# A change to a kernel

A Trainium2 kernel in raw Bass. Each change is traced through the code before it is run; then its result is given, and at the end why.

## The inputs

From the reference program:

~~~python
D_MODEL = 1024
BATCH = 1
SEQ = 512
DEPTH = 2
DEC_BATCH = 8
DEC_SEQ = 1
PAST_LEN = 1024
PAGE_SIZE = 128
N_MIXERS = 2
N_SWA_LAYERS = (DEPTH + 1) // 2
N_SSM_LAYERS = DEPTH // 2
HEAD_DIM = 64
N_HEADS = D_MODEL // HEAD_DIM
N_KV_HEADS = 4
GQA_GROUP = N_HEADS // N_KV_HEADS
WINDOW = 128
ATTN_BLOCK = WINDOW
CACHE_WIN = min(WINDOW, PAST_LEN)
PROMPT_WIN = min(WINDOW, SEQ)
SSM_GROUP = 16
N_SSM_GROUPS = D_MODEL // SSM_GROUP
SSM_STATE = 64
D_FF = 2816
CONV_W = 3
RMS_EPS = 1e-6
DT_MIN = 1e-3
DT_MAX = 1e-1
kernel_name = "swa_sink_s5_convffn_hybrid_step"
F32 = jnp.float32
~~~

The reference program's inputs, by name, type and shape:

~~~text
x_prompt: float32 [1, 512, 1024]
x_sample: float32 [8, 1, 1024]
cache_k: float32 [1, 8, 128, 4, 64]
cache_v: float32 [1, 8, 128, 4, 64]
state_ssm_re: float32 [1, 8, 64, 64]
state_ssm_im: float32 [1, 8, 64, 64]
state_conv: float32 [2, 8, 2, 5632]
norm_mix: float32 [2, 1024]
norm_ffn: float32 [2, 1024]
w_qkv: float32 [1, 1024, 1536]
w_o: float32 [1, 1024, 1024]
q_norm: float32 [1, 64]
k_norm: float32 [1, 64]
sinks: float32 [1, 16]
ssm_a_re: float32 [1, 64, 64]
ssm_a_im: float32 [1, 64, 64]
ssm_log_dt: float32 [1, 64]
ssm_b_re: float32 [1, 64, 64, 16]
ssm_b_im: float32 [1, 64, 64, 16]
ssm_c_re: float32 [1, 64, 16, 64]
ssm_c_im: float32 [1, 64, 16, 64]
ssm_d: float32 [1, 1024]
w_glu: float32 [1, 1024, 2048]
w_up: float32 [2, 1024, 5632]
conv_w: float32 [2, 3, 5632]
conv_b: float32 [2, 5632]
w_down: float32 [2, 2816, 1024]
~~~

## The kernel

This version passes the check below. Parts that the changes do not touch are left out, as marked.

~~~python
import math
from contextlib import ExitStack
import concourse.bass as bass
from concourse import mybir
ALU = mybir.AluOpType
ACT = mybir.ActivationFunctionType
AX = mybir.AxisListType
F32 = mybir.dt.float32
F32R = mybir.dt.float32r
BF16 = mybir.dt.bfloat16
P = 128
D, SEQ, NS = 1024, 512, 8
TOK = SEQ + NS
HALF = TOK // 2
KT = D // P
FF, F2 = 2816, 5632
NPAIR = FF // P // 2
HEADS, HD, KVH = 16, 64, 4
QK = (HEADS + KVH) // 2
NB = SEQ // P
GROUPS, GC, ST = 64, 16, 64
CH = 8
NC = SEQ // CH
GP = GROUPS // 2
JQ = 4
NJ = GP // JQ
# ... lines 27 to 45 left out
PREPARES = {"wo": 1, "dn01": 2, "glu": 3}
# ... lines 47 to 54 left out
def trunk_program(nc, i, o):
    with ExitStack() as ctx:
        sems = {}
        def sem(name):
            if name not in sems:
                sems[name] = ctx.enter_context(nc.semaphore(name))
            return sems[name]
        cur = [(nc.sbuf_base + 63) // 64 * 64]
        def place(name, cols, dt=F32, at=None):
            size = (cols * (2 if dt == BF16 else 4) + 31) // 32 * 32
            off = cur[0] if at is None else at
            if at is None:
                cur[0] += size
# ... lines 68 to 78 stand in the diff
        hid_lo, _ = place("hid_lo", NPAIR * TOK, F32R)
        op_hi, _ = place("op_hi", KT * TOK, F32R, at=D0)
        op_lo, _ = place("op_lo", KT * TOK, F32R, at=D0 + 4 * KT * TOK)
        D1 = cur[0]
        XW = NC + NS + 1
        UW = NC + 2 * NS
        YW = NC + NS
        cur[0] += 4 * (GROUPS * UW + 2 * GP * XW)
        qkvT, _ = place("qkvT", 12 * TOK, at=D1)
        vtok, _ = place("vtok", NB * 256, at=D1 + 48 * TOK)
        vc, _ = place("vc", NS * 256, at=D1 + 48 * TOK + 4096)
        kc, _ = place("kc", NS * 256, at=D0 + 8 * KT * TOK)
        new_rows, _ = place("new_rows", 512, at=D0 + 8 * KT * TOK + 8192)
        probs = [place(f"probs{b}", NB * 256, at=HX + 4096 * b)[0] for b in range(6)]
        probsT = [place(f"probsT{b}", 7 * P, at=HX + 24576 + 3584 * b)[0] for b in range(2)]
        mask, _ = place("mask", 256, at=HX + 31744)
        ksT, _ = place("ksT", NS * 2 * P, at=D0 + 25088)
        s_st, _ = place("s_st", P, at=D0 + 20864)
        s_pr, _ = place("s_pr", P, at=D0 + 21376)
        s_pT, _ = place("s_pT", P, at=D0 + 21888)
        q_new, _ = place("q_new", 8 * NS, at=HX + 32768)
        qn_sq, _ = place("qn_sq", 8 * NS, at=D0 + 22400)
        kp = [place("kp0", TOK, at=D0 + 8 * KT * TOK + 10240)[0]]
        k_rms = [place(f"k_rms{b}", TOK, at=D0 + 16384 + 2080 * b)[0] for b in range(2)]
        qn_rms, _ = place("qn_rms", 8 * NS, at=D0 + 20544)
        up_row = [place(f"up_row{b}", UCOL, at=D1 + 2112 * b)[0] for b in range(2)]
        conv = [place(f"conv{b}", TOK, at=D1 + 4224 + 2112 * b)[0] for b in range(2)]
        silu_g, _ = place("silu_g", TOK, at=D1 + 8448)
# ... lines 107 to 113 stand in the diff
        xst, _ = place("xst", GP * 2 * XW, at=D1 + 4 * GROUPS * UW)
        hg, _ = place("hg", KT * TOK, at=D1 + 4 * GROUPS * UW)
        z_hi, _ = place("z_hi", KT * TOK, F32R, at=D1)
        z_lo, _ = place("z_lo", KT * TOK, F32R, at=D1 + 4 * GROUPS * UW)
        glu_in = [place(f"glu_in{b}", TOK, at=D0 + 2112 * b)[0] for b in range(2)]
        glu_out, _ = place("glu_out", TOK, at=D0 + 4224)
        ones, _ = place("ones", P)
        head_mean, _ = place("head_mean", P)
        q_rms, _ = place("q_rms", 8 * 2 * NB)
        nq_rms, _ = place("nq_rms", 8 * 2 * NB)
        kq_gain, _ = place("kq_gain", 1)
        ident, _ = place("ident", P)
        ident16, _ = place("ident16", P, BF16)
        masks, _ = place("masks", 1024, BF16)
        gains, _ = place("gains", 4 * KT)
        qk_gain, _ = place("qk_gain", 2)
        dskip, _ = place("dskip", GROUPS)
        step_sel, _ = place("step_sel", CH)
        rstd_u, _ = place("rstd_u", UW)
        sink, _ = place("sink", HEADS)
        nsink, _ = place("nsink", HEADS)
        sink_row, _ = place("sink_row", 1)
        nsink_row, _ = place("nsink_row", 1)
        eps, _ = place("eps", 1)
        soft, _ = place("soft", 6 * 12)
        s_soft, _ = place("s_soft", 8)
# ... lines 140 to 142 left out
        rstd, _ = place("rstd", TOK)
        cw, _ = place("cw", 44 * 3)
        cb, _ = place("cb", 44)
        cbuf, _ = place("cbuf", 2 * 44 * NS)
        pre, _ = place("pre", 44 * NS)
        crow, _ = place("crow", 44 * 10)
        h0, _ = place("h0", 2 * GP * NS)
        ah0, _ = place("ah0", 2 * GP * NS)
        x_fin, _ = place("x_fin", 2 * GP)
        mag8, _ = place("mag8", GP)
        rec, REC = place("rec", JQ * 2 * P)
        ptmp, _ = place("ptmp", 2 * JQ * 64)
        bb, BB = place("bb", 2 * GP * GC)
        cc, CC = place("cc", 2 * GP * GC)
        NL = 9
        pw, _ = place("pw", NL * 2 * 2 * GP)
        ccd, _ = place("ccd", 4 * JQ * 2 * 2 * GC, at=BB)
        rsb = [sq[1], sqs]
        skip_d, _ = place("skip_d", GROUPS * GC, at=REC)
# ... lines 162 to 164 left out
        prm, _ = place("prm", 16 * GP, at=D0 + 8192)
        braw, _ = place("braw", 2 * GP * GC, at=D0)
        btmp, _ = place("btmp", 2 * GP * GC, at=D0 + 4096)
        assert cur[0] <= nc.sbuf_usable_end, (cur[0], nc.sbuf_usable_end)
        ps = ctx.enter_context(nc.psum_tensor("ps", [P, 8, 512], F32))
        def scratch(name, shape):
            return nc.dram_tensor(name, shape, F32).ap()
        g_scr = scratch("g_scr", (NJ, P, JQ * 2 * P))
        c_scr = scratch("c_scr", (NJ, P, JQ * 2 * P))
        e_scr = scratch("e_scr", (NJ, P, 2 * JQ * NC))
        h_scr = scratch("h_scr", (D, TOK))
# ... lines 176 to 200 left out
        def loop(eng, n, first, body):
            for k in range(first):
                body(k)
            with eng.Fori(first, n) as k:
                body(k)
# ... lines 206 to 211 stand in the diff
        def out_bank(j):
            return 6 if j < 3 else 6 + j % 2
        def lowest(blk):
            return P if blk == 0 else 0
# ... lines 216 to 220 left out
        def _(sp):
            def load_unit(stage, n):
                name, w, row, _, kt = INFO[stage]
                for b in range(2):
# ... lines 225 to 230 left out
                    src = i[w][bass.ds(at, 1)].rearrange("o p c -> (o p) c")
                    sp.dma_start(w_raw[b][:, 0:kt * P], src).then_inc(w_in[b], 16)
# ... lines 233 to 235 left out
            def store(dst, src):
                sp.dma_start(dst, src).then_inc(out_done, 16)
# ... lines 238 to 275 left out
                load_stage(s)
            def conv_out(layer):
# ... lines 278 to 297 stand in the diff
            for k in range(KT):
                if k % 2 == 0:
                    load_unit(*(("dn01", 2 + k // 2) if k < 4 else ("glu", k // 2 - 2)))
                sp.wait_ge(sem("h_done"), k + 1)
# ... lines 302 to 318 stand in the diff
                for t in range(CH):
# ... lines 320 to 327 stand in the diff
            store(o["x_fin"], x_fin[:])
            store(o["xs_new"], ah0[:])
# ... lines 330 to 340 left out
            sp.wait_ge(out_done, n_out[0])
        @block.gpsimd
# ... lines 343 to 353 stand in the diff
            for e in range(2):
                pool.dma_start(prm[64 * e:64 * e + 64, 2 * GP:3 * GP],
                               i["log_dt"][e:e + 1, :].to_broadcast([64, GP])).then_inc(prm_in, 16)
            for n, name in enumerate(("b_re", "b_im")):
                pool.dma_start(braw[:, n * GP * GC:(n + 1) * GP * GC], i[name]).then_inc(prm_in, 16)
            for n, name in enumerate(("c_re", "c_im")):
                pool.dma_start(cc[:, n * GP * GC:(n + 1) * GP * GC], i[name]).then_inc(prm_in, 16)
# ... lines 361 to 365 left out
            pool.dma_start(sink[:], i["sinks"].to_broadcast([P, HEADS])).then_inc(attn_in, 16)
            for n in range(NS):
                pool.dma_start(sink_row[n * HEADS:(n + 1) * HEADS, :], i["sink_col"]).then_inc(attn_in, 16)
# ... lines 369 to 372 left out
            def pre_rows():
# ... lines 374 to 376 left out
                for r, out in ((0, c3[:, 0]), (1, p3)):
                    after(pool.tensor_tensor(out, c3[:, r], w3[:, :, r:r + 1].to_broadcast([P, 44, NS]),
                                             ALU.mult))
                after(pool.tensor_tensor(p3, p3, c3[:, 0], ALU.add))
# ... lines 381 to 458 stand in the diff
                    pool.wait_ge(sem("resp_done"), j - 3)
                c4 = cc[:].rearrange("p (r q c) -> p q r c", r=2, q=GP)
# ... lines 461 to 467 left out
            pool.wait_ge(hid_ready, 2 * NPAIR)
            pool.wait_ge(crow_done, 44)
            u3 = u_in[:].rearrange("p (g c) -> p g c", g=GROUPS)
            pool.memset(u3[:, :, 0:NS], 0.0)
            pool.memset(u3[:, :, NS + NC:UW], 0.0).then_inc(sem("u_zeroed"), 1)
            pool.wait_ge(units_done, BASE["glu"] + 2)
            for h in range(2):
                pool.memset(toep[:, h * CH * 512:(h + 1) * CH * 512], 0.0).then_inc(sem("toep_zeroed"), 1)
                for j in (4 + 2 * h, 5 + 2 * h):
                    block_diagonals(j)
# ... lines 478 to 483 stand in the diff
                ins = pool.tensor_copy(x4[:, :, ri, 0:NS], h4[:, ri])
            ins.then_inc(sem("x_seeded"), 1)
# ... lines 486 to 502 stand in the diff
                                 x4[:, JQ * j:JQ * (j + 1), :, XW - 1:XW]).then_inc(sem("x_fin_done"), 1)
            pool.wait_ge(sem("conv_next_in"), 48)
            pre_rows()
        @block.scalar
        def _(act):
            def split(u, b, kt):
                act.wait_ge(w_in[b], 8 * (u - b) + 16)
                act.wait_ge(units_done, u + 1)
                act.activation(w_hi[b][:, 0:kt * P], w_raw[b][:, 0:kt * P], ACT.Copy).then_inc(hi_done, 1)
            def norm_in(n, k, b, slots=2):
# ... lines 513 to 515 left out
                if n in HX_NORM:
                    act.activation(tiles(hx_hi, k), tiles(x, k), ACT.Copy,
                                   scale=gains[:, bass.ds(n * KT + k, 1)]).then_inc(hx_hi_done, 1)
                if n == 2:
                    g = gains[:, bass.ds(n * KT + k, 1)]
                    act.activation(hg[:, bass.ds(k * TOK, SEQ)].rearrange("p (s c) -> p s c", s=CH),
# ... lines 522 to 527 stand in the diff
            def stage(name, work, last_k=None):
                n = INFO[name][3] // 2
# ... lines 530 to 532 left out
                def body(it, k):
                    for b in range(2):
                        u = BASE[name] + 2 * it + b
                        waits_norm = name in NORM_OF and isinstance(it, int) and it == 0 and b == 0
                        if waits_norm and name == "qkv":
                            norm_sd(0)
                        if k:
                            split(u + 2, b, k)
# ... lines 541 to 547 stand in the diff
                    with act.Fori(first, n - 1) as it:
                        body(it, kt)
# ... lines 550 to 565 left out
            def keys_turned(r):
                act.wait_ge(sem("ks_turned"), r + 1)
                act.activation(ksT[:, r * 1024:(r + 1) * 1024].rearrange("p (b t) -> p b t", t=P)[:, :, 1:P],
                               ps[:, 4:6, :].rearrange("p b (m t) -> p (b m) t", t=P)[:, :, 1:P],
                               ACT.Copy).then_inc(sem("ksT_done"), 1)
# ... lines 571 to 574 left out
            def prepare(it, b, u):
# ... lines 576 to 591 left out
                elif u >= 4:
                    tile_square(u, u - 2)
                    if u == 4:
                        act.wait_ge(sem("v_turned"), 1)
                        act.activation(vtok[:].rearrange("p (b c) -> p b c", b=2), ps[:, 6:8, :],
                                       ACT.Copy).then_inc(sem("vtok_done"), 1)
# ... lines 598 to 610 left out
            def attn_exp(a):
                act.wait_ge(sem("maxed"), a + 1)
                low, s, r = soft_of(a)
                for blk in range(NB):
                    v = probs[a % 6][:, blk * 256 + lowest(blk):blk * 256 + 256]
                    act.activation(v, v, ACT.Exp, bias=low[:, blk:blk + 1], scale=-1.0,
                                   accum_out=s[:, blk:blk + 1])
                act.activation(r, low, ACT.Exp, bias=sink[:, a_head(a):a_head(a) + 1]).then_inc(sem("exp_done"), 1)
            def attn_turn(a):
                act.wait_ge(sem("p_turned"), a + 1)
# ... lines 621 to 627 stand in the diff
            def sample_scores():
                act.wait_ge(sem("s_scored"), 1)
                act.activation(s_st[:].rearrange("p (m e g) -> p e m g", e=2, g=4),
                               ps[:, 6:8, 0:64].rearrange("p e (m g) -> p e m g", g=4),
                               ACT.Copy).then_inc(sem("s_st_done"), 1)
# ... lines 633 to 637 left out
            def sample_turn():
                act.wait_ge(sem("s_pturned"), 1)
                act.activation(s_pT[:], ps[:, 7, 2 * P:3 * P], ACT.Copy).then_inc(sem("s_pT_done"), 1)
            def sample_out():
                act.wait_ge(sem("s_out"), 1)
                act.activation(op_hi[:].rearrange("p (k t) -> p k t", k=KT)[:, :, SEQ:TOK],
                               ps[:, 7, 384:384 + NS * KT].rearrange("p (n k) -> p k n", n=NS),
                               ACT.Copy).then_inc(sem("o_hi"), 1)
# ... lines 646 to 649 left out
            for j in range(NPR):
# ... lines 651 to 656 left out
                    sample_turn()
                if j == 3:
# ... lines 659 to 664 stand in the diff
            def residual(n):
                def work(it, b, u):
# ... lines 667 to 669 left out
            def ffn(layer, half):
                tb = 44 * layer
                hb = (2 * layer + half) * NPAIR
                def hid_hi_of(it):
                    act.wait_ge(hid_prod, hb + it + 1)
                    act.activation(tiles(hid_hi, it), hid[:], ACT.Copy).then_inc(hid_hi_done, 1)
                def up(it, b, u):
                    t = 2 * it + b + 22 * half
                    act.wait_ge(evac, u + 3)
                    act.activation(crow[:, bass.ds(t * 10, 10)], up_row[b][:, UCOL - 10:UCOL],
                                   ACT.Copy).then_inc(crow_done, 1)
                    if not (hb == 0 and isinstance(it, int) and it == 0):
                        act.wait_ge(hid_prod, hb + it)
                    act.activation(conv[b][:], up_row[b][:, 2:UCOL], ACT.Identity,
                                   scale=cw[:, bass.ds(t * 3 + 2, 1)],
                                   bias=cb[:, bass.ds(t, 1)]).then_inc(conv_first, 1)
# ... lines 686 to 703 left out
            for j in range(NJ):
                act.wait_ge(sem("resp_done"), j + 1)
                act.activation(wst[:, j * 1024:j * 1024 + 512], ps[:, turn_bank(j), :],
# ... lines 707 to 712 stand in the diff
            for j in range(NJ + 1):
                if j >= 1:
# ... lines 715 to 718 left out
                    act.activation(z_hi[:, c0 + SEQ:c0 + TOK], ps[:, 6, 0:NS], ACT.Copy).then_inc(sem("z_hi"), 1)
# ... lines 720 to 741 left out
        def _(dve):
            dv = sem("dve_step")
            done = [0]
            def after(ins):
                done[0] += 1
                ins.then_inc(dv, 1)
                dve.wait_ge(dv, done[0])
            def split(u, b, kt):
                dve.wait_ge(hi_done, u + 1)
                dve.tensor_tensor(w_lo[b][:, 0:kt * P], w_raw[b][:, 0:kt * P],
                                  w_hi[b][:, 0:kt * P].bitcast(F32), ALU.subtract).then_inc(lo_done, 1)
            def norm_in(n, k, b, first=False):
# ... lines 754 to 756 left out
                else:
                    dve.wait_ge(sqs_done, n * KT + k)
                    dve.tensor_tensor(sqs[:], sqs[:], sq[b][:], ALU.add).then_inc(sqs_done, 1)
                if n in HX_NORM:
                    dve.wait_ge(hx_hi_done, HX_NORM[n] * KT + k + 1)
                    dve.scalar_tensor_tensor(tiles(hx_lo, k), tiles(x, k), gains[:, bass.ds(n * KT + k, 1)],
                                             tiles(hx_hi, k).bitcast(F32), ALU.mult,
                                             ALU.subtract).then_inc(hx_ready, 1)
            def norm_rstd(n):
                dve.wait_ge(sd_done, n + 1)
                dve.reciprocal(rstd[:], sq[0][:]).then_inc(rstd_done, 1)
                dve.wait_ge(rstd_done, n + 1)
            def stage(name, take, work=None):
# ... lines 770 to 787 left out
                first = n - 1 if name == "qkv" else 1 if name[:2] == "up" or name in PREPARES else 0
# ... lines 789 to 808 left out
            a_re, a_im, dt = pk[0], pk[1], pk[2]
            tt, ts, stt = dve.tensor_tensor, dve.tensor_scalar, dve.scalar_tensor_tensor
# ... lines 811 to 815 left out
            def cmul(out, a_r, a_i, src, n):
                s4 = src[:].rearrange("p (r q c) -> p r q c", r=2, q=GP)
                o4 = out[:].rearrange("p (r q c) -> p r q c", r=2, q=GP)
                t4 = btmp[:, 0:2 * GP * n].rearrange("p (r q c) -> p r q c", r=2, q=GP)
                tt(t4[:, 0], s4[:, 0], a_r, ALU.mult)
                after(tt(t4[:, 1], s4[:, 1], a_i, ALU.mult))
                after(tt(o4[:, 0], t4[:, 0], t4[:, 1], ALU.subtract))
                tt(t4[:, 0], s4[:, 1], a_r, ALU.mult)
                after(tt(t4[:, 1], s4[:, 0], a_i, ALU.mult))
                after(tt(o4[:, 1], t4[:, 0], t4[:, 1], ALU.add))
# ... lines 826 to 877 left out
            def key_norm(k):
# ... lines 879 to 882 left out
                stt(raw, raw, qk_gain[:, 1:2], k_rms[k][:], ALU.mult, ALU.mult).then_inc(sem("qk_normed"), 1)
# ... lines 884 to 925 left out
            def qkv(it, b, u):
# ... lines 927 to 948 left out
                        ins.then_inc(sem("first_taken"), 1)
            def weights(a):
# ... lines 951 to 963 stand in the diff
                   ALU.subtract).then_inc(op_ready, 1)
            def sample_max():
                dve.wait_ge(sem("s_turned"), 1)
                after(dve.tensor_reduce(s_soft[:, 0:1], ps[:, 7, P:2 * P], AX.X, ALU.max))
                ts(s_soft[:, 1:2], s_soft[:, 0:1], -SCALE, nsink_row[:], ALU.mult,
                   ALU.min).then_inc(sem("s_maxed"), 1)
            def sample_norm():
# ... lines 971 to 973 left out
                ts(s_pr[:], s_pr[:], s_soft[:, 5:6], None, ALU.mult).then_inc(sem("s_pr_done"), 1)
            def sample_out():
                dve.wait_ge(sem("o_hi"), 3)
                sc = ps[:, 7, 384:384 + NS * KT].rearrange("p (n k) -> p k n", n=NS)
                tt(op_lo[:].rearrange("p (k t) -> p k t", k=KT)[:, :, SEQ:TOK], sc,
                   op_hi[:].bitcast(F32).rearrange("p (k t) -> p k t", k=KT)[:, :, SEQ:TOK],
                   ALU.subtract).then_inc(op_ready, 1)
# ... lines 981 to 991 left out
            masked(1, 1)
            weights(1)
# ... lines 994 to 1000 stand in the diff
                    attn_out(j - 1)
# ... lines 1002 to 1014 left out
            def residual(name, n=None):
                def take(it, b, u):
                    m = 2 * it + b
                    dve.wait_ge(units_done, u + 3)
                    tt(halves(tiles(x, m)), acc(b), halves(tiles(x, m)), ALU.add).then_inc(evac, 1)
# ... lines 1020 to 1024 left out
            def ffn(layer, half):
# ... lines 1026 to 1033 left out
                def hid_lo_of(it):
                    dve.wait_ge(hid_hi_done, hb + it + 1)
                    dve.wait_ge(hid_prod, hb + it + 1)
                    tt(tiles(hid_lo, it), hid[:], tiles(hid_hi, it).bitcast(F32),
                       ALU.subtract).then_inc(hid_ready, 1)
                def take(it, b, u):
# ... lines 1040 to 1044 left out
                    tt(halves(up_row[b][:, 2:UCOL]), acc(b), halves(rstd[:]), ALU.mult).then_inc(evac, 1)
                def work(it, b, u):
# ... lines 1047 to 1051 left out
                    stt(c[:, 0:SEQ], up_row[b][:, 0:SEQ], cw[:, bass.ds(t * 3, 1)], c[:, 0:SEQ],
                        ALU.mult, ALU.add).then_inc(conv_part, 1)
                    tt(c[:, SEQ:TOK], c[:, SEQ:TOK], pre[:, bass.ds(t * NS, NS)], ALU.add)
                    dve.wait_ge(conv_part, n + 1)
                    stt(c[:, 0:SEQ], up_row[b][:, 1:1 + SEQ], cw[:, bass.ds(t * 3 + 1, 1)], c[:, 0:SEQ],
                        ALU.mult, ALU.add).then_inc(conv_done, 1)
# ... lines 1058 to 1067 left out
                hid_lo_of(NPAIR - 1)
                residual(f"dn{layer}{half}", 2 if (layer, half) == (0, 1) else None)
            residual("wo", 1)
            ffn(0, 0)
# ... lines 1072 to 1078 stand in the diff
                tt(v, v, rstd_u[:].rearrange("p (o c) -> p o c", o=1).to_broadcast([P, CH, UW]),
                   ALU.mult).then_inc(sem("u_ready"), 1)
            for j in range(NJ):
# ... lines 1082 to 1084 left out
                if j < 4:
                    dve.wait_ge(sd_done, 3)
                    q = slice(j * TOK // 4, (j + 1) * TOK // 4)
                    ins = dve.reciprocal(rstd[:, q], sq[0][:, q])
                    if j == 3:
                        ins.then_inc(rstd_done, 1)
                        dve.wait_ge(rstd_done, 3)
# ... lines 1092 to 1117 stand in the diff
                c0 = j * TOK
                in_steps = "p (c b s) -> p b s c"
                tt(z_lo[:, c0:c0 + SEQ].rearrange(in_steps, b=2, s=CH // 2), turned,
                   z_hi[:, c0:c0 + SEQ].bitcast(F32).rearrange(in_steps, b=2, s=CH // 2), ALU.subtract)
                tt(z_lo[:, c0 + SEQ:c0 + TOK], ps[:, 6, 0:NS],
                   z_hi[:, c0 + SEQ:c0 + TOK].bitcast(F32), ALU.subtract).then_inc(op_ready, 1)
            a4 = ah0[:].rearrange("p (r q n) -> p r q n", r=2, q=GP)
# ... lines 1125 to 1140 stand in the diff
                             a4[:, ri, JQ * j:JQ * (j + 1), :], ALU.add)
                ins.then_inc(sem("v_used"), 1)
                if j >= 2:
                    dve.wait_ge(sem("x_done"), j - 1)
                for ri in range(2):
                    for q in range(JQ):
                        at = (ri * JQ + q) * NC
                        ins = dve.tensor_tensor_scan(
                            zst[b][:, at:at + NC],
                            mag8[:, JQ * j + q:JQ * j + q + 1].to_broadcast([P, NC]),
# ... lines 1151 to 1156 stand in the diff
                z_part(j)
            def glu(it, b, u):
# ... lines 1159 to 1162 left out
                else:
                    dve.wait_ge(sem("tanh_done"), it + 1)
                    stt(glu_out[:], glu_in[1][:], 1.0, glu_in[0][:], ALU.add, ALU.mult).then_inc(evac, 1)
                    dve.wait_ge(evac, u + 3)
                    stt(tiles(x, it), glu_out[:], 0.5, tiles(x, it), ALU.mult, ALU.add).then_inc(sem("glu_done"), 1)
# ... lines 1168 to 1173 left out
        def _(pe):
# ... lines 1175 to 1332 left out
            def turn(a):
                pe.wait_ge(sem("p_done"), a + 1)
                if a % 2:
                    pe.wait_ge(sem("pT_even"), a // 2 + 1)
                elif a >= 2:
                    pe.wait_ge(sem("pT_odd"), a // 2)
# ... lines 1339 to 1344 left out
                ins.then_inc(sem("p_turned"), 1)
            def pv(j):
                p, g, _ = a_split(2 * j)
                pe.wait_ge(sem("pT_even"), j + 1)
                pe.wait_ge(sem("pT_odd"), j + 1)
# ... lines 1350 to 1359 left out
                ins.then_inc(sem("pv_done"), 1)
# ... lines 1361 to 1376 left out
            pe.wait_ge(sem("maxed"), HEADS)
# ... lines 1378 to 1382 left out
            for j in range(NJ):
                g4 = wst[:, j * 1024:(j + 1) * 1024].rearrange("p (q r n) -> p q r n", q=JQ, r=2)
                if j == 0:
                    pe.wait_ge(sem("g_in"), 16 * NJ)
# ... lines 1387 to 1394 left out
                for q in range(JQ):
                    gp = JQ * j + q
                    c0 = (gp % 16) * 2 * GC
                    for ri in range(2):
                        pe.matmul(ps[:, 6 + gp // 16, c0:c0 + 2 * GC], g4[:, q, ri, :],
                                  ccd_view(j)[:, q, ri], start=(ri == 0), stop=(ri == 1))
                    for ri in range(2):
                        m = 2 * q + ri
                        ins = pe.transpose(ps[:, turn_bank(j) + m // 4, (m % 4) * P:(m % 4) * P + P],
# ... lines 1404 to 1410 stand in the diff
                    gp = JQ * j + q
                    for ri in range(2):
# ... lines 1413 to 1419 left out
            def outputs(j):
                pe.wait_ge(sem(f"c_in{j % 2}"), 16 * (j // 2 + 1))
                pe.wait_ge(sem("x_done"), j + 1)
                if j == 0:
                    pe.wait_ge(sem("toep_in0"), 16 * CH)
                    pe.wait_ge(sem("x_seeded"), 1)
                    pe.wait_ge(sem("rsb_done"), 2)
                if j == NJ // 2:
                    pe.wait_ge(sem("toep_in1"), 16 * CH)
# ... lines 1429 to 1455 left out
            pe.wait_ge(sem("wst_act"), NJ)
            pe.wait_ge(sem("wst_dve"), NJ)
# ... lines 1458 to 1469 left out
def kernel(**inputs):
# ... lines 1471 to 1495 left out
    off = np.full((P, P), -1e30)
# ... lines 1497 to 1501 left out
    d["dskip"] = np.tile(a["ssm_d"][0].reshape(GROUPS, GC).T, (CH, 1))
# ... lines 1503 to 1521 left out
    arrays, ins, res = {}, {}, {}
    for name, v in d.items():
        v = np.ascontiguousarray(v)
        arrays[f"in_{name}"] = v
        ins[name] = nc.dram_tensor(f"in_{name}", v.shape, _mybir.dt.from_np(v.dtype), kind="ExternalInput").ap()
    for name, shape in outs.items():
        res[name] = nc.dram_tensor(f"out_{name}", shape, _mybir.dt.from_np(f), kind="ExternalOutput").ap()
# ... lines 1529 to 1542 left out
~~~

## The check

Each version is built for the chip and then run in the instruction-level simulator with its race detector on. The run must end, and the outputs must be finite and agree with the reference within bounds. A version can fail by a data race, a semaphore race, a deadlock, NaN or inf, wrong values, a read of memory that it has not written, or a refusal by the build. The simulator fills memory that was never written with NaN and refuses most reads of bytes that still belong to an earlier tile. The race detector takes semaphore waits and drains, with what follows from them, as order. Queue order serves between TensorE's matmuls and transposes, except in the row-tile case below; on another engine it does not order a compute instruction's write after an earlier compute instruction's read, whatever the distance. It also counts as data races, when nothing orders them, two engines on one PSUM bank and 32-partition quadrant, reads included; two matmuls from different row tiles of one tiling mode into one bank and quadrant; and two Pool instructions in which different Q7 cores both read or both write the same 16 partitions, the cores being counted from each operand's start partition. A wait on an engine's compute instruction covers its earlier compute instructions. Most reads of SBUF or PSUM bytes last written under another tensor's name are refused, padding included.

## Change 1, to the kernel above

~~~diff
--- before.py
+++ after.py
@@ -68,11 +68,12 @@
             t = nc.alloc_sbuf_tensor_at(name, [P, cols], dt, offset=off)
             return t, off
         x, _ = place("x", KT * TOK)
-        w_raw, w_hi, w_lo = [], [], []
+        w_raw, w_hi, w_lo, w_end = [], [], [], []
         for b in range(2):
-            w_raw.append(place(f"w_raw{b}", NPAIR * P)[0])
-            w_hi.append(place(f"w_hi{b}", NPAIR * P, F32R)[0])
-            w_lo.append(place(f"w_lo{b}", NPAIR * P, F32R)[0])
+            for group, name, dt in ((w_raw, "w_raw", F32), (w_hi, "w_hi", F32R), (w_lo, "w_lo", F32R)):
+                t, off = place(f"{name}{b}", NPAIR * P, dt)
+                group.append(t)
+                w_end.append(off + 4 * KT * P)
         hx_hi, HX = place("hx_hi", KT * TOK, F32R)
         hx_lo, _ = place("hx_lo", KT * TOK, F32R)
         hid_hi, D0 = place("hid_hi", NPAIR * TOK, F32R)
@@ -107,7 +108,9 @@
         hid, _ = place("hid", TOK, at=D1 + 10560)
         toep, _ = place("toep", CH * GROUPS * GC, at=D0)
         recs = [place(f"recs{b}", JQ * 2 * P, at=D0 + 32768 + 4096 * b)[0] for b in range(2)]
-        rots = [place(f"rots{b}", 2 * JQ * NC, at=D0 + 40960 + 2048 * b)[0] for b in range(2)]
+        ROTS = 5
+        rots = [[place(f"rot{b}_{r}", JQ * NC, at=D0 + 40960 + 2048 * b + 1024 * r if b < 2 else w_end[2 * b - 4 + r])[0]
+                 for r in range(2)] for b in range(ROTS)]
         wst, _ = place("wst", GP * 2 * P, at=HX)
         yc = [place(f"yc{b}", CH * P, at=HX + 4 * CH * P * b)[0] for b in range(2)]
         u_in, _ = place("u_in", GROUPS * UW, at=D1)
@@ -206,6 +209,11 @@
         def ccd_view(j):
             n = JQ * 2 * 2 * GC
             return ccd[:, (j % 4) * n:(j % 4 + 1) * n].rearrange("p (q r e c) -> p q r e c", q=JQ, r=2, e=2)
+        h3 = h_scr.rearrange("(g c) t -> c g t", c=GC)
+        def gather(eng, k, s):
+            dst = u_in[GC * s:GC * (s + 1), :].rearrange("p (g c) -> p g c", g=GROUPS)
+            eng.dma_start(dst[:, CH * k:CH * (k + 1), NS:NS + NC],
+                          h3[:, CH * k:CH * (k + 1), s * NC:(s + 1) * NC]).then_inc(sem("u_in"), 16)
         def soft_of(a):
             s = soft[:, 12 * (a % 6):12 * (a % 6) + 12]
             return s[:, 0:4], s[:, 4:8], s[:, 8:12]
@@ -278,20 +286,18 @@
                 sp.wait_ge(crow_done, 44 * (layer + 1))
                 store(o["conv_rows"][layer], crow[:])
                 store(o["conv_second"][layer], cbuf[:, 44 * NS:2 * 44 * NS])
-            sp.wait_ge(sem("scr_out"), 16 * 3 * NJ)
             u3 = u_in[:].rearrange("p (g c) -> p g c", g=GROUPS)
-            h3 = h_scr.rearrange("(g c) t -> c g t", c=GC)
             def u_tile(k):
                 sp.wait_ge(sem(f"h_out{k % 2}"), 16 * (k // 2 + 1))
+                for s in range(CH // 2):
+                    gather(sp, k, s)
                 g = slice(CH * k, CH * (k + 1))
-                for s in range(CH):
-                    sp.dma_start(u3[GC * s:GC * (s + 1), g, NS:NS + NC],
-                                 h3[:, g, s * NC:(s + 1) * NC]).then_inc(sem("u_in"), 16)
                 sp.dma_start(u3[0:GC, g, 0:NS], h3[:, g, SEQ:TOK]).then_inc(sem("u_in"), 16)
                 sp.dma_start(u3[P - GC:P, g, NS + NC:UW], h3[:, g, SEQ:TOK]).then_inc(sem("u_in"), 16)
             load_unit("dn01", 0)
             load_unit("dn01", 1)
             sp.wait_ge(units_done, BASE["dn01"] + 2)
+            sp.wait_ge(sem("g_out"), 16 * NJ)
             for j in range(NJ):
                 sp.dma_start(wst[:, j * 1024:(j + 1) * 1024], g_scr[j]).then_inc(sem("g_in"), 16)
             sp.wait_ge(sem("u_zeroed"), 1)
@@ -302,17 +308,23 @@
                 sp.dma_start(h_scr[k * P:(k + 1) * P, :], tiles(hg, k)).then_inc(sem(f"h_out{k % 2}"), 16)
                 if k >= 1:
                     u_tile(k - 1)
-            def load_step(j):
-                if j >= 2:
-                    sp.wait_ge(sem("x_done"), j - 1)
-                sp.dma_start(rots[j % 2][:], e_scr[j]).then_inc(sem(f"e_in{j % 2}"), 16)
+            def load_rots(j):
+                if j >= ROTS:
+                    sp.wait_ge(sem("x_done"), j - ROTS + 1)
+                for r in range(2):
+                    sp.dma_start(rots[j % ROTS][r][:], e_scr[j][:, r * JQ * NC:(r + 1) * JQ * NC]
+                                 ).then_inc(sem(f"e_in{j % ROTS}"), 16)
+            def load_recs(j):
                 if j >= 2:
                     sp.wait_ge(sem("y_mm"), j - 1)
                 sp.dma_start(recs[j % 2][:], c_scr[j]).then_inc(sem(f"c_in{j % 2}"), 16)
             u_tile(KT - 1)
             sp.wait_ge(units_done, BASE["glu"] + 2)
-            load_step(0)
-            load_step(1)
+            sp.wait_ge(sem("c_out"), 16 * NJ)
+            sp.wait_ge(sem("e_out"), 16 * NJ)
+            load_rots(0)
+            load_rots(1)
+            load_recs(0)
             for h in range(2):
                 sp.wait_ge(sem("rsb_full"), h + 1)
                 sp.wait_ge(sem("toep_zeroed"), h + 1)
@@ -320,8 +332,15 @@
                     n, c = GC * (t + 1), CH * h + t
                     sp.dma_start(toep[0:n, c * 512:(c + 1) * 512],
                                  rsb[h][P - n:P, 0:512]).then_inc(sem(f"toep_in{h}"), 16)
+                if h == 0:
+                    load_rots(2)
+                    load_recs(1)
+                    load_rots(3)
+                    load_rots(4)
             for j in range(2, NJ):
-                load_step(j)
+                load_recs(j)
+                if j + 3 < NJ:
+                    load_rots(j + 3)
             conv_out(0)
             sp.wait_ge(sem("x_fin_done"), NJ)
             sp.wait_ge(sem("v_used"), NJ)
@@ -343,11 +362,10 @@
         def _(pool):
             pl = sem("pool_step")
             done = [0]
-            def after(ins, j=None):
+            def after(ins):
                 done[0] += 1
                 ins.then_inc(pl, 1)
-                pool.wait_ge(pl, done[0] if j is None else j * per[0] + done[0])
-            per = [0]
+                pool.wait_ge(pl, done[0])
             pool.dma_start(ones[:], i["ones"]).then_inc(ones_in, 16)
             for n, name in enumerate(("a_re", "a_im")):
                 pool.dma_start(prm[:, n * GP:(n + 1) * GP], i[name]).then_inc(prm_in, 16)
@@ -381,78 +399,69 @@
                 pool.sem_inc(sem("pre_done"), 1)
             pool.wait_ge(conv_in, 48)
             pre_rows()
-            for a in range(HEADS):
-                pool.wait_ge(sem("r_done"), a + 1)
-                for blk in range(NB):
-                    v = probs[a % 6][:, blk * 256 + lowest(blk):blk * 256 + 256]
-                    ins = pool.tensor_scalar(v, v, soft_of(a)[2][:, blk:blk + 1], None, ALU.mult)
-                ins.then_inc(sem("p_done"), 1)
             pool.wait_ge(sem("bb_done"), 1)
-            start = done[0]
-            done[0] = 0
-            def cmul(j, o_re, o_im, a_re, a_im, b_re, b_im, n, conj=False):
+            def cmul(o_re, o_im, a_re, a_im, b_re, b_im, n, conj=False):
                 t0 = ptmp[:, 0:JQ * n].rearrange("p (q n) -> p q n", q=JQ)
                 t1 = ptmp[:, JQ * 64:JQ * (64 + n)].rearrange("p (q n) -> p q n", q=JQ)
                 tt = pool.tensor_tensor
-                after(tt(t0, a_re, b_re, ALU.mult), j)
-                after(tt(t1, a_im, b_im, ALU.mult), j)
-                after(tt(o_re, t0, t1, ALU.add if conj else ALU.subtract), j)
-                after(tt(t0, a_im, b_re, ALU.mult), j)
-                after(tt(t1, a_re, b_im, ALU.mult), j)
-                after(tt(o_im, t0, t1, ALU.subtract if conj else ALU.add), j)
+                tt(t0, a_re, b_re, ALU.mult)
+                after(tt(t1, a_im, b_im, ALU.mult))
+                after(tt(o_re, t0, t1, ALU.add if conj else ALU.subtract))
+                tt(t0, a_im, b_re, ALU.mult)
+                after(tt(t1, a_re, b_im, ALU.mult))
+                after(tt(o_im, t0, t1, ALU.subtract if conj else ALU.add))
             def power(level, kind, j, n):
                 res = []
                 for ri in range(2):
-                    at = ((level * 2 + ri) * 2 + kind) * GP
-                    res.append(pw[:, bass.ds(at + j * JQ, JQ)].rearrange("p (q o) -> p q o", o=1)
-                               .to_broadcast([P, JQ, n]))
+                    at = ((level * 2 + ri) * 2 + kind) * GP + j * JQ
+                    res.append(pw[:, at:at + JQ].rearrange("p (q o) -> p q o", o=1).to_broadcast([P, JQ, n]))
                 return res
-            def tables(j):
-                done[0] = start
-                base_step = 0
-                r5 = rec[:].rearrange("p (q r s c) -> p q r s c", q=JQ, r=2, s=CH)
-                r4 = rec[:].rearrange("p (q r n) -> p q r n", q=JQ, r=2)
-                def seed(src, s):
-                    for ri in range(2):
-                        v = src[:, bass.ds(ri * GP * GC + j * JQ * GC, JQ * GC)].rearrange(
-                            "p (q c) -> p q c", q=JQ)
-                        after(pool.tensor_copy(r5[:, :, ri, s, :], v), j)
-                def blk(ri, s, n):
-                    return r4[:, :, ri, s * GC:(s + n) * GC]
-                seed(bb, CH - 1)
+            r5 = rec[:].rearrange("p (q r s c) -> p q r s c", q=JQ, r=2, s=CH)
+            r4 = rec[:].rearrange("p (q r n) -> p q r n", q=JQ, r=2)
+            def seed(src, s, j):
+                for ri in range(2):
+                    at = ri * GP * GC + j * JQ * GC
+                    ins = pool.tensor_copy(r5[:, :, ri, s, :],
+                                           src[:, at:at + JQ * GC].rearrange("p (q c) -> p q c", q=JQ))
+                after(ins)
+            def blk(ri, s, n):
+                return r4[:, :, ri, s * GC:(s + n) * GC]
+            for j in range(NJ):
+                if j >= 1:
+                    pool.wait_ge(sem("g_out"), 16 * j)
+                seed(bb, CH - 1, j)
                 for lev, dst, src, n in ((0, 6, 7, 1), (1, 4, 6, 2), (2, 0, 4, 4)):
                     pr, pi = power(lev, 0, j, n * GC)
-                    cmul(j, blk(0, dst, n), blk(1, dst, n), blk(0, src, n), blk(1, src, n), pr, pi, n * GC)
-                pool.dma_start(g_scr[bass.ds(j, 1)].rearrange("o p c -> (o p) c"), rec[:]).then_inc(scr, 16)
-                pool.wait_ge(scr, 48 * j + 16)
-                seed(cc, 0)
+                    cmul(blk(0, dst, n), blk(1, dst, n), blk(0, src, n), blk(1, src, n), pr, pi, n * GC)
+                pool.dma_start(g_scr[j], rec[:]).then_inc(sem("g_out"), 16)
+            for j in range(NJ):
+                pool.wait_ge(sem("g_out"), 16 * NJ) if j == 0 else pool.wait_ge(sem("c_out"), 16 * j)
+                seed(cc, 0, j)
                 pr, pi = power(0, 0, j, GC)
-                cmul(j, blk(0, 1, 1), blk(1, 1, 1), blk(0, 0, 1), blk(1, 0, 1), pr, pi, GC, True)
+                cmul(blk(0, 1, 1), blk(1, 1, 1), blk(0, 0, 1), blk(1, 0, 1), pr, pi, GC, True)
                 for ri in range(2):
-                    after(pool.tensor_copy(r5[:, :, ri, 0, :], r5[:, :, ri, 1, :]), j)
+                    ins = pool.tensor_copy(r5[:, :, ri, 0, :], r5[:, :, ri, 1, :])
+                after(ins)
                 for lev, dst, src, n in ((0, 1, 0, 1), (1, 2, 0, 2), (2, 4, 0, 4)):
                     pr, pi = power(lev, 0, j, n * GC)
-                    cmul(j, blk(0, dst, n), blk(1, dst, n), blk(0, src, n), blk(1, src, n), pr, pi,
+                    cmul(blk(0, dst, n), blk(1, dst, n), blk(0, src, n), blk(1, src, n), pr, pi,
                          n * GC, True)
-                pool.dma_start(c_scr[bass.ds(j, 1)].rearrange("o p c -> (o p) c"), rec[:]).then_inc(scr, 16)
-                pool.wait_ge(scr, 48 * j + 32)
-                e4 = rec[:, 0:2 * JQ * NC].rearrange("p (r q c) -> p r q c", r=2, q=JQ)
+                pool.dma_start(c_scr[j], rec[:]).then_inc(sem("c_out"), 16)
+            pool.wait_ge(sem("c_out"), 16 * NJ)
+            for j in range(NJ):
+                if j >= 2:
+                    pool.wait_ge(sem("e_out"), 16 * (j - 1))
+                e_t = rec[:, j % 2 * 2 * JQ * NC:(j % 2 + 1) * 2 * JQ * NC]
+                e4 = e_t.rearrange("p (r q c) -> p r q c", r=2, q=JQ)
                 for ri, v in enumerate(power(3, 1, j, 1)):
-                    after(pool.tensor_copy(e4[:, ri, :, 0:1], v), j)
+                    ins = pool.tensor_copy(e4[:, ri, :, 0:1], v)
+                after(ins)
                 for lev in range(6):
                     n = 1 << lev
                     pr, pi = power(3 + lev, 1, j, n)
-                    cmul(j, e4[:, 0, :, n:2 * n], e4[:, 1, :, n:2 * n], e4[:, 0, :, 0:n],
+                    cmul(e4[:, 0, :, n:2 * n], e4[:, 1, :, n:2 * n], e4[:, 0, :, 0:n],
                          e4[:, 1, :, 0:n], pr, pi, n)
-                pool.dma_start(e_scr[bass.ds(j, 1)].rearrange("o p c -> (o p) c"),
-                               rec[:, 0:2 * JQ * NC]).then_inc(scr, 16)
-                pool.wait_ge(scr, 48 * j + 48)
-                assert done[0] - start == per[0], done[0] - start
-            scr = sem("scr_out")
-            per[0] = 2 * 4 + 6 * (3 + 1 + 3 + 6)
-            for j in range(NJ):
-                tables(j)
-            done[0] = start + NJ * per[0]
+                pool.dma_start(e_scr[j], e_t).then_inc(sem("e_out"), 16)
             def block_diagonals(j):
                 d = ccd_view(j)
                 if j >= 4:
@@ -478,6 +487,12 @@
             x4 = xst[:].rearrange("p (q r c) -> p q r c", q=GP, r=2)
             for b in range(2):
                 pool.wait_ge(sem(f"h_out{b}"), 8 * KT)
+            pool.wait_ge(sem("rstd_u_done"), 1)
+            pool.wait_ge(sem("u_in"), 16 * (CH + 2) * KT)
+            for k in range(KT // 2, KT):
+                v = u3[:, CH * k:CH * (k + 1), :]
+                pool.tensor_tensor(v, v, rstd_u[:].rearrange("p (o c) -> p o c", o=1).to_broadcast([P, CH, UW]),
+                                   ALU.mult).then_inc(sem("u_ready_late"), 1)
             pool.memset(x4[:, :, :, NS:NS + 1], 0.0)
             h4 = h0[:].rearrange("p (r q n) -> p r q n", r=2, q=GP)
             for ri in range(2):
@@ -486,17 +501,17 @@
             f3 = x_fin[:].rearrange("p (q r) -> p q r", r=2)
             for j in range(NJ):
                 z = zst[j % 2][:].rearrange("p (r q c) -> p r q c", r=2, q=JQ)
-                e = rots[j % 2][:].rearrange("p (r q c) -> p r q c", r=2, q=JQ)
+                e = [t[:].rearrange("p (q c) -> p q c", q=JQ) for t in rots[j % ROTS]]
                 t0 = ptmp[:, 0:JQ * 64].rearrange("p (q c) -> p q c", q=JQ)
                 t1 = ptmp[:, JQ * 64:JQ * 128].rearrange("p (q c) -> p q c", q=JQ)
                 out = x4[:, JQ * j:JQ * (j + 1), :, NS + 1:NS + 1 + NC]
                 pool.wait_ge(sem("z_done"), j + 1)
                 tt = pool.tensor_tensor
-                tt(t0, z[:, 0], e[:, 0], ALU.mult)
-                after(tt(t1, z[:, 1], e[:, 1], ALU.mult))
+                tt(t0, z[:, 0], e[0], ALU.mult)
+                after(tt(t1, z[:, 1], e[1], ALU.mult))
                 after(tt(out[:, :, 0, :], t0, t1, ALU.subtract))
-                tt(t0, z[:, 1], e[:, 0], ALU.mult)
-                after(tt(t1, z[:, 0], e[:, 1], ALU.mult))
+                tt(t0, z[:, 1], e[0], ALU.mult)
+                after(tt(t1, z[:, 0], e[1], ALU.mult))
                 tt(out[:, :, 1, :], t0, t1, ALU.add).then_inc(sem("x_done"), 1)
                 pool.wait_ge(sem("x_done"), j + 1)
                 pool.tensor_copy(f3[:, JQ * j:JQ * (j + 1)].rearrange("p q (r o) -> p q r o", o=1),
@@ -522,6 +537,14 @@
                                    by_step(x[:, bass.ds(k * TOK, SEQ)]), ACT.Copy, scale=g)
                     act.activation(hg[:, bass.ds(k * TOK + SEQ, NS)], x[:, bass.ds(k * TOK + SEQ, NS)],
                                    ACT.Copy, scale=g).then_inc(sem("h_done"), 1)
+                    if k == 0:
+                        act.wait_ge(sem("u_zeroed"), 1)
+                    else:
+                        gather_half(k - 1)
+            def gather_half(k):
+                act.wait_ge(sem(f"h_out{k % 2}"), 16 * (k // 2 + 1))
+                for s in range(CH // 2, CH):
+                    gather(act, k, s)
             def norm_sd(n):
                 act.wait_ge(stat_done, n + 1)
                 act.activation(halves(sq[0][:]), stat_at(n), ACT.Sqrt, bias=eps[:]).then_inc(sd_done, 1)
@@ -541,7 +564,7 @@
                         if waits_norm and name != "qkv":
                             norm_sd(NORM_OF[name])
                         work(it, b, u)
-                first = n - 1 if name == "qkv" else 1 if name[:2] == "up" else 0
+                first = n - 1 if name in ("qkv", "dn01") else 1 if name[:2] == "up" else 0
                 for it in range(first):
                     body(it, kt)
                 if first < n - 1:
@@ -621,7 +644,7 @@
                 if a >= 2:
                     act.wait_ge(sem("pv_done"), a // 2)
                 act.activation(probsT[a % 2][:], ps[:, 4:6, :].rearrange("p b c -> p (b c)")[:, 0:7 * P],
-                               ACT.Copy).then_inc(sem("pT_even"), 1)
+                               ACT.Copy).then_inc(sem("pT_odd" if a % 2 else "pT_even"), 1)
             def attn_out(j):
                 act.wait_ge(sem("pv_done"), j + 1)
                 act.activation(tiles(op_hi, j)[:, 0:SEQ], ps[:, out_bank(j), :], ACT.Copy).then_inc(sem("o_hi"), 1)
@@ -659,6 +682,7 @@
                     sample_out()
                 if j >= 1:
                     attn_out(j - 1)
+                attn_turn(2 * j + 1)
                 if j + 1 < NPR:
                     attn_exp(2 * j + 3)
             attn_out(NPR - 1)
@@ -707,6 +731,8 @@
                                ACT.Copy).then_inc(sem("wst_act"), 1)
                 if j == 0:
                     norm_sd(2)
+                if j == 1:
+                    gather_half(KT - 1)
                 if j % 4 == 3:
                     h = j // 4
                     act.activation(rsb[h][:, 0:512], ps[:, 6 + h, :], ACT.Copy).then_inc(sem("rsb_done"), 1)
@@ -951,13 +977,11 @@
                 dve.wait_ge(sem("exp_done"), a + 1)
                 _, s, r = soft_of(a)
                 after(tt(s, s, r, ALU.add))
-                dve.reciprocal(r, s).then_inc(sem("r_done"), 1)
-            def attn_turn(a):
-                dve.wait_ge(sem("p_turned"), a + 1)
-                if a >= 2:
-                    dve.wait_ge(sem("pv_done"), a // 2)
-                dve.tensor_copy(probsT[a % 2][:], ps[:, 4:6, :].rearrange("p b c -> p (b c)")[:, 0:7 * P]
-                                ).then_inc(sem("pT_odd"), 1)
+                after(dve.reciprocal(r, s))
+                for blk in range(NB):
+                    v = probs[a % 6][:, blk * 256 + lowest(blk):blk * 256 + 256]
+                    ins = ts(v, v, r[:, blk:blk + 1], None, ALU.mult)
+                ins.then_inc(sem("p_done"), 1)
             def attn_out(j):
                 dve.wait_ge(sem("o_hi"), j + 1 if j < 2 else j + 2)
                 tt(tiles(op_lo, j)[:, 0:SEQ], ps[:, out_bank(j), :], tiles(op_hi, j)[:, 0:SEQ].bitcast(F32),
@@ -994,7 +1018,6 @@
             for j in range(NPR):
                 if j + 2 < NPR:
                     masked(j + 2, 0)
-                attn_turn(2 * j + 1)
                 if j + 1 < NPR:
                     weights(2 * j + 2)
                 if j in (1, 2):
@@ -1072,7 +1095,6 @@
             ffn(0, 1)
             dve.wait_ge(late_in, 32)
             sel = rstd_u[:, NS:NS + NC]
-            per_step = rstd[:, 0:SEQ].rearrange("p (c s) -> p s c", s=CH)
             u3 = u_in[:].rearrange("p (g c) -> p g c", g=GROUPS)
             def scale_u(k):
                 v = u3[:, CH * k:CH * (k + 1), :]
@@ -1092,26 +1114,27 @@
                 if j == 4:
                     dve.tensor_copy(rstd_u[:, 0:NS], rstd[:, SEQ:TOK])
                     dve.tensor_copy(rstd_u[:, NS + NC:UW], rstd[:, SEQ:TOK])
-                    after(ts(sel, per_step[:, 0], step_sel[:, 0:1], None, ALU.mult))
-                    for s in range(1, CH):
-                        after(stt(sel, per_step[:, s], step_sel[:, s:s + 1], sel, ALU.mult, ALU.add))
+                    picked = ptmp[:].rearrange("p (c s) -> p c s", s=CH)
+                    after(tt(picked, rstd[:, 0:SEQ].rearrange("p (c s) -> p c s", s=CH),
+                             step_sel[:].rearrange("p (o s) -> p o s", o=1).to_broadcast([P, NC, CH]), ALU.mult))
+                    dve.tensor_reduce(sel, picked, AX.X, ALU.add).then_inc(sem("rstd_u_done"), 1)
+                    dve.wait_ge(sem("rstd_u_done"), 1)
                 if j >= 5:
                     dve.wait_ge(sem("u_in"), 16 * (CH + 2) * KT)
                     scale_u(j - 5)
+                if j == 1:
+                    dve.wait_ge(sem("e_out"), 16 * NJ)
+                    tt(skip_d[:].rearrange("p (g c) -> p g c", c=GC),
+                       dskip[:].rearrange("p (g o) -> p g o", o=1).to_broadcast([P, GROUPS, GC]),
+                       ident[:, P - GC:P].rearrange("p (o c) -> p o c", o=1).to_broadcast([P, GROUPS, GC]),
+                       ALU.mult).then_inc(sem("skip_made"), 1)
                 if j % 4 == 3:
                     h = j // 4
-                    if h == 0:
-                        tt(skip_d[:].rearrange("p (g c) -> p g c", c=GC),
-                           dskip[:].rearrange("p (g o) -> p g o", o=1).to_broadcast([P, GROUPS, GC]),
-                           ident[:, P - GC:P].rearrange("p (o c) -> p o c", o=1).to_broadcast([P, GROUPS, GC]),
-                           ALU.mult).then_inc(sem("skip_made"), 1)
                     dve.wait_ge(sem("rsb_done"), h + 1)
                     dve.wait_ge(sem("skip_made"), 1)
                     tt(rsb[h][:, 0:512], rsb[h][:, 0:512], skip_d[:, h * 512:(h + 1) * 512],
                        ALU.add).then_inc(sem("rsb_full"), 1)
             dve.wait_ge(sem("rsb_full"), 2)
-            for k in range(3, KT):
-                scale_u(k)
             def z_part(j):
                 dve.wait_ge(sem("z_hi"), j + 1)
                 dve.wait_ge(sem("x_fin_done"), j + 1)
@@ -1125,16 +1148,16 @@
             for j in range(NJ):
                 b = j % 2
                 v = [ps[:, 2 * b + ri, 0:288].rearrange("p (q c) -> p q c", q=JQ) for ri in range(2)]
-                e = rots[b][:].rearrange("p (r q c) -> p r q c", r=2, q=JQ)
+                e = [t[:].rearrange("p (q c) -> p q c", q=JQ) for t in rots[j % ROTS]]
                 vr = [t[:].rearrange("p (q c) -> p q c", q=JQ) for t in vrot]
                 vt = [t[:].rearrange("p (q c) -> p q c", q=JQ) for t in vtmp]
                 dve.wait_ge(sem("v_done"), j + 1)
-                dve.wait_ge(sem(f"e_in{b}"), 16 * (j // 2 + 1))
-                tt(vt[0], v[0][:, :, 0:NC], e[:, 0], ALU.mult)
-                after(tt(vt[1], v[1][:, :, 0:NC], e[:, 1], ALU.mult))
+                dve.wait_ge(sem(f"e_in{j % ROTS}"), 32 * (j // ROTS + 1))
+                tt(vt[0], v[0][:, :, 0:NC], e[0], ALU.mult)
+                after(tt(vt[1], v[1][:, :, 0:NC], e[1], ALU.mult))
                 after(tt(vr[0], vt[0], vt[1], ALU.add))
-                tt(vt[0], v[1][:, :, 0:NC], e[:, 0], ALU.mult)
-                after(tt(vt[1], v[0][:, :, 0:NC], e[:, 1], ALU.mult))
+                tt(vt[0], v[1][:, :, 0:NC], e[0], ALU.mult)
+                after(tt(vt[1], v[0][:, :, 0:NC], e[1], ALU.mult))
                 after(tt(vr[1], vt[0], vt[1], ALU.subtract))
                 for ri in range(2):
                     ins = tt(a4[:, ri, JQ * j:JQ * (j + 1), :], v[ri][:, :, NC:NC + NS],
@@ -1151,6 +1174,8 @@
                             vrot[ri][:, q * NC:(q + 1) * NC], 0.0, ALU.mult, ALU.add)
                 ins.then_inc(sem("z_done"), 1)
                 dve.wait_ge(sem("z_done"), j + 1)
+                if j == 0:
+                    scale_u(3)
                 if j >= 3:
                     z_part(j - 3)
             for j in range(NJ - 3, NJ):
@@ -1404,7 +1429,10 @@
                                            g4[:, q, ri, :], ident[:])
                 ins.then_inc(sem("resp_done"), 1)
             def states_in(j):
-                pe.wait_ge(sem("u_ready"), j + 1)
+                if j < KT // 2:
+                    pe.wait_ge(sem("u_ready"), j + 1)
+                else:
+                    pe.wait_ge(sem("u_ready_late"), j + 1 - KT // 2)
                 if j >= 2:
                     pe.wait_ge(sem("v_used"), j - 1)
                 for q in range(JQ):
~~~

### Trace

1. Hunks in order.
- `w_end`: byte offsets past column KT*P of `w_raw`, `w_hi`, `w_lo`.
- `rots`: five slots, two tensors each; slots 2-4 sit in those tails.
- `gather` helper, semaphore `u_in`.
- SP: half the gathers; `scr_out` replaced by `g_out`, `c_out`, `e_out`; `load_step` split into `load_rots` and `load_recs`.
- Pool: `after` simplified; softmax scaling removed; tables become three unrolled loops over g, c, e; late `u_in` scaling; new `rots` views.
- ACT: gathers inside `norm_in`, `dn01` unrolled, odd `attn_turn`, last gather at j == 1.
- DVE: probability scaling in `weights`, no `attn_turn`, `picked` in `ptmp`, `skip_d` at j == 1, fewer `scale_u`, `e_in` over five slots.
- PE: `states_in` waits on `u_ready_late` for j >= 4.

2. Tails. NPAIR = 11, so a buffer has 5632 bytes and KT*P uses 4096, leaving 1536. A rot is JQ*NC = 256 floats, 1024 bytes. Indices `2 * b - 4 + r` for b = 2..4 run 0..5, and `w_end` has six entries. Are the tails still in use by dn01 (kt 11)? SP passes `sp.wait_ge(units_done, BASE["glu"] + 2)` before any `load_rots`. From `split`, which waits `units_done, u + 1` to reuse unit u-2's buffer, the count runs two ahead, so that wait covers every dn01 unit. Glu writes only 0:kt*P, and KT = 8 fits its z operand. The tails are free, and each rot is written under its own name before it is read.

3. `e_in`. Slot b receives two DMAs of 16; DVE waits `32 * (j // ROTS + 1)`. For j = 0 both must land. `load_rots(5)` waits `x_done` 1, which follows Pool's reads and, through `z_done`, DVE's reads and its earlier wait for 32. j = 5 then waits 64. Each wait asks for the full total outstanding, so partial counts cannot mislead it.

4. SP order for deadlock: rots 0, 1, recs 0, first toep half, rots 2, recs 1, rots 3, 4, second toep half, then recs(2) on `y_mm` 1, rots(5) on `x_done` 1, up to recs(4) on `y_mm` 3 and rots(7) on `x_done` 3, then recs(5) to recs(7) on `y_mm` 4 to 6. Each is met by a step whose rots and recs were already issued. No cycle appears.

5. Gathers. Each k has 4 from SP, 4 from ACT and 2 sample copies: 10, matching `16 * (CH + 2) * KT`. Waits are for the total 1280. ACT waits `h_out{k%2}` at `16 * (k // 2 + 1)`: can store k+2 confuse it? SP issues store 2 only after `u_tile(0)`, where it waited `h_out0` >= 16, so one store per semaphore is in flight. Bytes under the gathers formerly belonged to `qkvT`, `up_row`, `conv`, `silu_g` and `hid`; ACT waits `u_zeroed`, which Pool raises after `hid_ready` 2*NPAIR and `crow_done` 44. Both come before dn01, so that wait is satisfiable.

6. Could ACT's wait on `h_out` lock with SP's `load_unit`? At k = 0 SP loads dn01 pair 2, which needs the splits of pair 1; `body` splits u+2 ahead of `work`, so unit 3 is split before `gather_half(0)`. At k = 6 SP loads glu pair 1 and needs glu pair 0 split, which would sit in dn01's last iteration; the call of that iteration and `load_unit`'s own waits are left out. No failure is shown by the printed lines. Unrolling dn01 on ACT makes k an int, as `f"h_out{k % 2}"` needs.

7. Softmax move. `after(dve.reciprocal(r, s))` precedes the four `ts` that take r as pointer scalar, so the stale-scalar hazard is covered. ACT's `attn_turn(2j+1)` waits `p_turned` 2j+2; head 1's weights are made before DVE's loop and later ones follow `attn_exp(2j+3)` of the previous trip. `pT_odd` is raised once per odd head. Banks 4-5 are read by ACT after `p_turned`. Closed.

8. Pool `cmul`. `tt(t0…)` is unwaited but `after(tt(t1…))` covers it, being earlier on the engine; `o_re` is waited before t0 is rewritten. All operands start at partition 0, so cores own the same partitions. Last `power` index: ((8*2+1)*2+1)*32+28+4 = 1152 = NL*128, in bounds.

9. g loop: trip j waits `g_out, 16 * j` before `seed` rewrites `rec`. One DMA is in flight at a time, so the count is exact. The c loop is alike with `c_out, 16 * j`, its first trip waiting all of `g_out`. Closed.

10. e loop: is its count exact too? `e_t` alternates between two halves of `rec` (512 columns each). Lines: `if j >= 2: pool.wait_ge(sem("e_out"), 16 * (j - 1))` and `pool.dma_start(e_scr[j], e_t).then_inc(sem("e_out"), 16)`.
- j = 0: no wait; half 0 filled; DMA 0 issued.
- j = 1: no wait; half 1 filled; DMA 1 issued with DMA 0 possibly in flight.
- j = 2: waits `e_out` >= 16 before rewriting half 0, which DMA 0 reads.

The 16 can come from DMA 1, or from a mixture of both DMAs' single-engine increments. The Trainium skill's DMA page says that two DMAs in flight sharing one semaphore can pass such a wait before the earlier one has landed, and asks for one semaphore per in-flight slot. j = 5 waits 64 with DMAs 3 and 4 possibly pending; j = 7 waits 96 with 5 and 6.

11. Could something else order DMA 0 before DMA 1? Between them Pool runs two copies and six `cmul` calls with waits only on `pool_step`. Sharing the Pool queue is no substitute: the same page says DMAs through one engine or queue are not ordered and completion is not FIFO. Time spent is not order. Elsewhere two-slot streams use parity names, `h_out{k%2}`, `c_in{j % 2}`; `e_out` does not. So the wait can be met by different increments, and the rewrite of half 0 against DMA 0's read rests on that wait. This stands.

12. Remaining. `picked` is NC*CH = 512 columns, exactly `ptmp`; DVE waited `e_out` 128 at j == 1, after Pool's last table use, and Pool's later use waits `rstd_u_done`. `skip_d` over `rec` is likewise behind `e_out` 128, a full total. `tensor_reduce` over s gives [P, NC] for `sel`, adding seven zeros if `step_sel` is one-hot.

13. Scaling: DVE does tiles 0-2 in its table loop and 3 after j = 0 of the main loop; PE's `states_in(3)` needs `u_ready` 4, while DVE's j = 0 needs only `v_done` 1. Pool does 4-7 after `rstd_u_done` and all of `u_in`. No cycle.

14. Ranking: slots, gathers, attention and deadlock close on printed lines, with the dn01/glu split undecided by them. The one standing fault is the e loop's single completion counter with two DMAs outstanding, first met at Pool's wait for j = 2, independent of values. The forecast is a semaphore race on `e_out`; the overwrite of `rec` under a running DMA is its consequence.

Verdict before the run: it fails with a semaphore race (chance of passing: 17 in 100).

### Result

The version failed with a semaphore race.

~~~text
SemaphoreRace: Pool (I-1521) waits for semaphore $148 e_out >= 16, which can be met by Pool (I-1455) (incremented it to 16) and also by Pool (I-1519) (incremented it to 32): on hardware the wait may pass after either.
~~~

## Trying a fix

Step 10 found this. The message's Pool wait `e_out` >= 16 is j = 2's; I-1455 and I-1519 are the DMAs of j = 0 and j = 1, either able to meet it. A repair needs one counter per half of `rec`, with SP and DVE waiting for both totals.

~~~diff
--- before.py
+++ after.py
@@ -322,5 +322,6 @@
             sp.wait_ge(units_done, BASE["glu"] + 2)
             sp.wait_ge(sem("c_out"), 16 * NJ)
-            sp.wait_ge(sem("e_out"), 16 * NJ)
+            for b in range(2):
+                sp.wait_ge(sem(f"e_out{b}"), 8 * NJ)
             load_rots(0)
             load_rots(1)
@@ -451,5 +452,5 @@
             for j in range(NJ):
                 if j >= 2:
-                    pool.wait_ge(sem("e_out"), 16 * (j - 1))
+                    pool.wait_ge(sem(f"e_out{j % 2}"), 16 * (j // 2))
                 e_t = rec[:, j % 2 * 2 * JQ * NC:(j % 2 + 1) * 2 * JQ * NC]
                 e4 = e_t.rearrange("p (r q c) -> p r q c", r=2, q=JQ)
@@ -462,5 +463,5 @@
                     cmul(e4[:, 0, :, n:2 * n], e4[:, 1, :, n:2 * n], e4[:, 0, :, 0:n],
                          e4[:, 1, :, 0:n], pr, pi, n)
-                pool.dma_start(e_scr[j], e_t).then_inc(sem("e_out"), 16)
+                pool.dma_start(e_scr[j], e_t).then_inc(sem(f"e_out{j % 2}"), 16)
             def block_diagonals(j):
                 d = ccd_view(j)
@@ -1124,5 +1125,6 @@
                     scale_u(j - 5)
                 if j == 1:
-                    dve.wait_ge(sem("e_out"), 16 * NJ)
+                    for b in range(2):
+                        dve.wait_ge(sem(f"e_out{b}"), 8 * NJ)
                     tt(skip_d[:].rearrange("p (g c) -> p g c", c=GC),
                        dskip[:].rearrange("p (g o) -> p g o", o=1).to_broadcast([P, GROUPS, GC]),
~~~

Each half now has its own counter and at most one DMA in flight on it. The wait at j asks for 16 * (j // 2), exactly the DMAs issued on that half before it. Four DMAs per half give 64 = 8 * NJ, the total that SP and DVE await. One more semaphore is used. The remaining risk is a fault the first one hid, such as the dn01/glu split order behind left-out lines. Chance of passing: 84 in 100.

The patched version passed the check.

The pass confirms that one counter per half of `rec` removes the race, and shows no second fault behind it in the simulator; the patched version was not run on a chip. The patch cures the fault and gives up nothing: one half can still be filled while the other half's DMA runs. All printed uses of `e_out` are mended. The word "needs" before the patch is too strong: by the rule, a wait for all `16 * j` increments on the one `e_out` would also end the race, at the price of one DMA in flight at a time. No run shows that version.

## Why change 1 failed

The rule is on the Trainium skill's DMA page: two DMAs in flight that share a semaphore can fill each other's count. Before the change Pool waited for the full `scr` total after each table's DMA, so one was in flight at a time.

A chip is exposed too: half 0 could be overwritten while the first DMA still reads it, so `e_scr` could get wrong rotations. How often is not run.

The trace in hindsight. The forecast was right. Step 10 decided it, with step 11 ruling out the Pool queue as an order; step 10's later waits, 64 at j = 5 and 96 at j = 7, recount correctly. Step 5's count holds: the ten DMAs of each k are the `CH + 2` of `16 * (CH + 2) * KT`, all eight k have 80, and 80 times 16 is 1280. Step 6 rested on left-out lines, the last dn01 call and `load_unit`'s waits. The patched version's pass settles that doubt in the simulator, along with the slots, gathers, attention and scaling of steps 2 to 5, 7, 12 and 13, since these lines stand unchanged there, apart from the SP and DVE waits on `e_out`, which are split by half. Step 13 names only `v_done` 1 for DVE's j = 0; that trip also waits for `e_in0` at 32, which `load_rots(0)` supplies without needing `states_in(3)`.

To carry over. When a loop is changed so that several DMAs can be in flight on one semaphore, look at each wait for fewer than all outstanding increments. An increment that the wait does not count is safe if it is ordered after the wait or after the increments that the wait counts. Where it is ordered after neither, give each in-flight slot its own counter, or wait for the full total.
